# Two-layer modulated trunk with gated linear attention, Fourier mixing and convolutional feed-forward

A Trainium2 kernel in Tile, and a series of changes to it. Each change is traced through the code, then its result is given.

The kernel carries eight row blocks of 128 channels by 1152 tokens through a gated linear attention layer, a feed-forward, a Fourier mixing layer, a second feed-forward and a final norm. The large projections run on TensorE as three matmuls (`mm3`) over high and low halves, as `split` makes them for weights; matrix products accumulate in PSUM and are evicted by ScalarE and VectorE; GpSimd shares the elementwise work. Large activations live in 14 `page` slots of tag `u`, small ones in tags `t` and `m3`, weights pass through `wr` and `wh`, and the folded Fourier weights go through the DRAM tiles `wprime`. A `queue` of generators, advanced by `tick`, interleaves the modulation matmuls with the main loops. The order between engines comes from tracked reads and writes of tiles, and a slot is reused only after every access to its earlier tile.

## The kernel

This version passes the check below.

~~~python
from contextlib import ExitStack, contextmanager
import numpy as np
import concourse.bass as bass
import concourse.tile as tile
from concourse import mybir
F32 = mybir.dt.float32
F32R = mybir.dt.float32r
I32 = mybir.dt.int32
U8 = mybir.dt.uint8
AF = mybir.ActivationFunctionType
ALU = mybir.AluOpType
PSUM = bass.MemoryType.PSUM
DRAM = bass.MemoryType.DRAM
P = 128
D = 1024
KT = D // P
LAT = 1024
CTX = 128
T = LAT + CTX
CH = 384
NCH = 3
FFN = 2816
NF = FFN // P
H = 4
EPS = 1e-6
TAU = 16.0
LEVELS = (64, 32, 16, 8, 4, 2, 1)
NP2 = 258 + 256
EXP_SET = "natural_log_exp_and_others"
DBG = None
def trunk(tc, a, o):
    nc = tc.nc
    V, S, G, PE = nc.vector, nc.scalar, nc.gpsimd, nc.tensor
    ctx = ExitStack()
    con = ctx.enter_context(tc.tile_pool(name="con", bufs=1))
    sb = ctx.enter_context(tc.tile_pool(name="sb", bufs=1))
    pp = ctx.enter_context(tc.tile_pool(name="pp", bufs=1, space=PSUM))
    dr = ctx.enter_context(tc.tile_pool(name="dr", bufs=1, space=DRAM))
    def page(name, dt=F32):
        return sb.tile([P, 2 * T], dt, tag="u", bufs=14, name=name)
    def t15(name, dt=F32):
        return sb.tile([P, CH], dt, tag="t", bufs=5, name=name)
    def t30(name, dt=F32):
        return sb.tile([P, 2, CH], dt, tag="m3", bufs=4, name=name)
    def mm_ps(name):
        return pp.tile([P, 512], F32, tag="mm", bufs=3, name=name)
    def at_ps(name):
        return pp.tile([P, 512], F32, tag="at", bufs=4, name=name)
    def cols(ch):
        return slice(ch * CH, (ch + 1) * CH)
    def parts(ch):
        return [(slice(0, CH), 0)] if ch < 2 else [(slice(0, LAT - 2 * CH), 0), (slice(LAT - 2 * CH, CH), 1)]
    def raw_w(src, n, name):
        raw = sb.tile([P, 1032], F32, tag="wr", bufs=2, name=name)
        nc.sync.dma_start(raw[:, :n], src)
        return raw
    def split(raw, n, name):
        hi = sb.tile([P, 1032], F32R, tag="wh", bufs=6, name=name + "h")
        lo = sb.tile([P, 1032], F32R, tag="wh", bufs=6, name=name + "l")
        S.activation(hi[:, :n], raw[:, :n], AF.Copy)
        G.tensor_tensor(lo[:, :n], raw[:, :n], hi[:, :n].bitcast(F32), op=ALU.subtract)
        return hi, lo
    def weight(src, n, name):
        with tc.high_priority():
            return split(raw_w(src, n, name), n, name)
    def mm3(ps, whl, xhl, first, last):
        (wh, wl), (xh, xl) = whl, xhl
        PE.matmul(ps, lhsT=wh, rhs=xh, start=first, stop=False)
        PE.matmul(ps, lhsT=wh, rhs=xl, start=False, stop=False)
        PE.matmul(ps, lhsT=wl, rhs=xh, start=False, stop=last)
    def const(name, shape, dt=F32, src=None):
        t = con.tile(shape, dt, name=name)
        if src is not None:
            nc.sync.dma_start(t, src)
        return t
    cs = const("cs", [P, KT, 32], src=a["cc"])
    sel = const("sel", [P, 8], src=a["sel"])
    with tc.tile_critical():
        S.activation(cs, cs, AF.Silu)
        S.preload_act_table_set(EXP_SET)
    ident = const("ident", [P, P], src=a["ident"])
    bmod = const("bmod", [P, 2, 6, 8], src=a["bmod"])
    gains = const("gains", [P, 5, KT], src=a["gains"])
    b_g = const("b_g", [P, 2, H], src=a["b_g"])
    gng = const("gng", [P, 2], src=a["gng"])
    convw = const("convw", [P, 2, 3, NF], src=a["convw"])
    convb = const("convb", [P, 2, NF], src=a["convb"])
    mask = const("mask", [P, len(LEVELS), P], U8)
    mraw = sb.tile([P, 1032], F32, tag="wr", bufs=2, name="mraw")
    nc.sync.dma_start(mraw[:, :len(LEVELS) * P], a["mask"])
    V.tensor_copy(mask.rearrange("p l i -> p (l i)"), mraw[:, :len(LEVELS) * P])
    nones = const("nones", [P, P])
    V.memset(nones, -1.0)
    o256 = const("o256", [P, P])
    V.memset(o256, 1.0 / 256.0)
    mean = const("mean", [P, 2])
    V.memset(mean, 1.0 / D)
    epsc = const("epsc", [P, 1])
    V.memset(epsc, EPS)
    reset = const("reset", [P, CH])
    V.memset(reset, 1.0)
    V.memset(reset.rearrange("p (c i) -> p c i", i=P)[:, :, 0:1], 0.0)
    modT = const("modT", [P, 2, 6, 8, 2])
    scA = const("scA", [P, 4, 8, 2])
    def mod_steps(l, js, get):
        for j in js:
            ps = pp.tile([P, 256], F32, tag="md", bufs=1, name=f"mod{l}{j}")
            for k in range(KT):
                w = get(l, j, k)
                for g in range(4):
                    PE.matmul(ps[32 * g:32 * g + 32, :], lhsT=cs[:, k, :], rhs=w[:, g * 256:(g + 1) * 256],
                              start=(k == 0), stop=(k == KT - 1), tile_position=(0, 32 * g))
                yield
            row = t15(f"mrow{l}{j}")
            S.activation(row[:, :256], ps, AF.Copy)
            pt = pp.tile([P, 256], F32, tag="md", bufs=1, name=f"modt{l}{j}")
            for h in range(2):
                PE.matmul(pt[:, h * 8:h * 8 + 8], lhsT=row[:, h * P:(h + 1) * P], rhs=sel, start=True, stop=True)
            bv = bmod[:, l, j, :].rearrange("p (g s) -> p g s", s=2)[:, :, :, None].to_broadcast([P, 4, 2, 2])
            V.tensor_tensor(modT[:, l, j].rearrange("p (g s) c -> p g s c", s=2),
                            pt[:, :16].rearrange("p (s g c) -> p g s c", s=2, g=4), bv, op=ALU.add)
            yield
    def mod_tile(l, j, k):
        w = sb.tile([P, D], F32, tag="wm", bufs=1, name=f"wm{l}{j}{k}")
        nc.sync.dma_start(w, a["wmod"][l, j, k])
        return w
    queue = []
    def tick(n=1):
        for _ in range(n):
            while queue:
                try:
                    next(queue[0])
                    break
                except StopIteration:
                    queue.pop(0)
    def finish():
        while queue:
            tick()
    @contextmanager
    def later(n):
        tc.cur_priority = tc.cur_priority + n
        yield
        tc.cur_priority = tc.cur_priority - n
    def scale_of(i, l, j):
        V.scalar_tensor_tensor(scA[:, i], modT[:, l, j], 1.0, gains[:, i, :, None].to_broadcast([P, 8, 2]),
                               op0=ALU.add, op1=ALU.mult)
        return lambda m, c: scA[:, i, m, c:c + 1]
    def vec(l, j):
        return lambda m, c: modT[:, l, j, m, c:c + 1]
    def rstd(X, ch):
        acc = t15(f"acc{ch}")
        for m in range(KT):
            if m == 0:
                S.activation(acc, X(m, ch), AF.Square)
            else:
                sq = t15(f"sq{ch}")
                S.activation(sq, X(m, ch), AF.Square)
                V.tensor_tensor(acc, acc, sq, op=ALU.add)
        ps = at_ps(f"var{ch}")
        for c in range(3):
            PE.matmul(ps[:, 2 * c:2 * c + 2], lhsT=acc[:, c * P:(c + 1) * P], rhs=mean, start=True, stop=True)
        v = sb.tile([P, 3, 4], F32, tag="nw", bufs=2, name=f"nw{ch}")
        half, y, w = (v[:, :, i] for i in range(3))
        V.tensor_scalar(w, ps[:, :6].rearrange("p (c two) -> p c two", two=2)[:, :, 0], EPS, None, op0=ALU.add)
        V.tensor_scalar(half, w, 0.5, None, op0=ALU.mult)
        V.tensor_scalar(y.bitcast(I32), w.bitcast(I32), 1, None, op0=ALU.logical_shift_right)
        V.tensor_scalar(y.bitcast(I32), y.bitcast(I32), -1, 0x5F3759DF, op0=ALU.mult, op1=ALU.add)
        for _ in range(3):
            V.tensor_tensor(w, y, y, op=ALU.mult)
            V.tensor_tensor(w, w, half, op=ALU.mult)
            V.scalar_tensor_tensor(y, w, -1.5, y, op0=ALU.add, op1=ALU.mult)
        dg = t15(f"dg{ch}")
        V.tensor_tensor(dg.rearrange("p (c i) -> p c i", c=3), ident[:, None, :].to_broadcast([P, 3, P]),
                        y[:, :, None].to_broadcast([P, 3, P]), op=ALU.mult)
        pr = at_ps(f"rstd{ch}")
        PE.matmul(pr[:, :CH], lhsT=nones, rhs=dg, start=True, stop=True)
        return pr
    def norm_split(X, ch, A, B, Hp):
        pr = rstd(X, ch)
        prs = t15(f"prs{ch}")
        S.activation(prs, pr[:, :CH], AF.Copy)
        for m in range(KT):
            hi, lo = Hp[m][:, ch * CH:(ch + 1) * CH], Hp[m][:, T + ch * CH:T + (ch + 1) * CH]
            u = t30(f"u{ch}")
            if m in (2, 5, 7):
                G.tensor_tensor(u[:, 0], X(m, ch), prs, op=ALU.mult)
                for s, c in parts(ch):
                    S.activation(hi[:, s], u[:, 0, s], AF.Identity, bias=B(m, c), scale=A(m, c))
                    S.activation(u[:, 1, s], u[:, 0, s], AF.Identity, bias=B(m, c), scale=A(m, c))
                G.tensor_tensor(lo, u[:, 1], hi.bitcast(F32), op=ALU.subtract)
                continue
            for s, c in parts(ch):
                V.scalar_tensor_tensor(u[:, 0, s], X(m, ch)[:, s], A(m, c), pr[:, s], op0=ALU.mult, op1=ALU.mult)
                S.activation(hi[:, s], u[:, 0, s], AF.Identity, bias=B(m, c))
                V.scalar_tensor_tensor(lo[:, s], u[:, 0, s], B(m, c), hi[:, s].bitcast(F32),
                                       op0=ALU.add, op1=ALU.subtract)
    def xpages(name):
        pages = [page(f"{name}{i}") for i in range(4)]
        def X(m, ch):
            return pages[m // 2][:, (m % 2) * T + ch * CH:(m % 2) * T + (ch + 1) * CH]
        def whole(m):
            return pages[m // 2][:, (m % 2) * T:(m % 2) * T + T]
        return pages, X, whole
    def load_x(pages, src):
        for i in range(4):
            nc.sync.dma_start(pages[i].rearrange("p (m t) -> p m t", m=2),
                              src[2 * i:2 * i + 2].rearrange("m p t -> p m t"))
    def hcol(Hp, k, ch):
        return Hp[k][:, ch * CH:(ch + 1) * CH], Hp[k][:, T + ch * CH:T + (ch + 1) * CH]
    xp, X, _ = xpages("x")
    load_x(xp, a["xT"])
    def first_tiles(l, j, k):
        if k % 2 == 0:
            w = page(f"wm{j}{k}")
            nc.sync.dma_start(w[:, :2048].rearrange("p (k n) -> p k n", k=2),
                              a["wmod"][l, j, k:k + 2].rearrange("k p n -> p k n"))
            first_tiles.w = w
        return first_tiles.w[:, (k % 2) * 1024:(k % 2 + 1) * 1024]
    queue.append(mod_steps(0, (1, 0), first_tiles))
    finish()
    queue.append(mod_steps(0, (2, 3, 4, 5), mod_tile))
    Hp = [page(f"h{k}", F32R) for k in range(KT)]
    A, B = scale_of(0, 0, 1), vec(0, 0)
    for ch in range(NCH):
        norm_split(X, ch, A, B, Hp)
    W3 = sb.tile([P, 2, 512], F32R, tag="w4", bufs=1, name="W3")[:96]
    w3r = sb.tile([P, 1032], F32, tag="wr", bufs=2, name="w3r")
    nc.sync.dma_start(w3r[:96, :1024], a["wg2"])
    w3f = W3.rearrange("p z n -> p (z n)")
    S.activation(w3f, w3r[:96, :1024], AF.Copy)
    V.tensor_tensor(w3f[64:96], w3r[64:96, :1024], w3f[64:96].bitcast(F32), op=ALU.subtract)
    def proj(whl, evict, n=P, name="pj"):
        for ch in range(NCH):
            ps = mm_ps(f"{name}{ch}")
            for k in range(KT):
                mm3(ps[:n, :CH], [w[:, k * n:(k + 1) * n] for w in whl], hcol(Hp, k, ch), k == 0, k == KT - 1)
            evict(ch, ps)
            tick()
    G3 = sb.tile([P, T], F32R, tag="g4", bufs=1, name="G3")[:96]
    def ev_glr(ch, ps):
        S.activation(G3[:, cols(ch)], ps[:96, :CH], AF.Copy)
        V.tensor_tensor(G3[32:64, cols(ch)], ps[32:64, :CH], G3[32:64, cols(ch)].bitcast(F32), op=ALU.subtract)
    proj(weight(a["wglr"], KT * 96, "wglr"), ev_glr, n=96, name="glr")
    ot_dram = [dr.tile([2, P, T], F32, name=f"ot{h}") for h in range(3)]
    FB = T
    def gla_qk(h):
        qk = page(f"qk{h}")
        proj(weight(a["wqkvr"][h, 1], 1024, f"wk{h}"),
             lambda ch, ps: V.tensor_copy(qk[:, cols(ch)], ps[:, :CH]), name="pk")
        proj(weight(a["wqkvr"][h, 0], 1024, f"wq{h}"),
             lambda ch, ps: S.activation(qk[:, T + ch * CH:T + (ch + 1) * CH], ps[:, :CH], AF.Copy,
                                         scale=float(P) ** -0.5), name="pq")
        return qk
    def gla_gates(h):
        bb = page(f"bb{h}")
        for ch in range(NCH):
            for z in range(2):
                ps = mm_ps(f"lg{z}")
                PE.matmul(ps[:, :CH], lhsT=W3[:, z, h * P:(h + 1) * P], rhs=G3[:, cols(ch)], start=True, stop=True)
                e, m = t15("ge"), t15("gm")
                bias = b_g[:, z, h:h + 1]
                S.activation(e, ps[:, :CH], AF.Abs, bias=bias)
                V.tensor_scalar(m, ps[:, :CH], bias, 0.0, op0=ALU.add, op1=ALU.min)
                S.activation(e, e, AF.Exp, scale=-1.0)
                S.activation(e, e, AF.Ln, bias=1.0)
                V.tensor_tensor(m, m, e, op=ALU.subtract)
                out = bb[:, z * FB + ch * CH:z * FB + (ch + 1) * CH]
                if z == 0:
                    V.tensor_tensor_scan(out, reset, m, 0.0, op0=ALU.mult, op1=ALU.add)
                else:
                    V.tensor_tensor_scan(out[:, ::-1], reset, m[:, ::-1], 0.0, op0=ALU.mult, op1=ALU.add)
        return bb
    def gla_v(h):
        v = page(f"v{h}")
        whl = [weight(a["wqkvr"][h, 2 + i], 1024, f"wv{h}{i}") for i in range(2)]
        for c in range(9):
            ps = mm_ps(f"pv{c}")
            for k in range(KT):
                wh, wl = (w[:, (k % 4) * 256:(k % 4) * 256 + 256] for w in whl[k // 4])
                xh, xl = Hp[k][:, c * P:(c + 1) * P], Hp[k][:, T + c * P:T + (c + 1) * P]
                mm3(ps[:, :256], (xh, xl), (wh, wl), k == 0, k == KT - 1)
            S.activation(v[:, c * 256:(c + 1) * 256], ps[:, :256], AF.Copy)
            if c % 3 == 2:
                tick()
        return v
    def gla_r(h):
        r = page(f"r{h}")
        for i in range(2):
            proj(weight(a["wqkvr"][h, 4 + i], 1024, f"wr{h}{i}"),
                 lambda ch, ps: S.activation(r[:, i * T + ch * CH:i * T + (ch + 1) * CH], ps[:, :CH], AF.Copy),
                 name="pr")
        with tc.tile_critical():
            S.activation(r, r, AF.Silu)
            S.preload_act_table_set(EXP_SET)
        return r
    def view(t, off, *dims):
        return bass.AP(tensor=t.tensor, offset=t.offset + off, ap=[list(t.ap[0]), *[list(d) for d in dims]])
    def new_state(z, h, ps):
        st = sb.tile([P, 256], F32, tag="sb", bufs=4, name="ns")
        V.tensor_copy(st, ps[:, :256])
        nc.sync.dma_start(o["state"][z, h], st)
    def khat(qk, bb, z, cg):
        e = t15("ke")
        ref = view(bb, z * FB + cg * CH + (P - 1 if z == 0 else 0), [P, 3], [0, P])
        b = bb[:, z * FB + cg * CH:z * FB + (cg + 1) * CH]
        V.tensor_tensor(e.rearrange("p (c i) -> p c i", i=P), ref, b.rearrange("p (c i) -> p c i", i=P), op=ALU.subtract)
        S.activation(e, e, AF.Exp, scale=1.0 / TAU)
        G.tensor_tensor(e, e, qk[:, cols(cg)], op=ALU.mult)
        ps = at_ps("kt")
        for c in range(3):
            PE.transpose(ps[:, c * P:(c + 1) * P], e[:, c * P:(c + 1) * P], ident)
        kt = sb.tile([P, CH], F32, tag="kt", bufs=2, name="kt")
        S.activation(kt, ps[:, :CH], AF.Copy)
        return kt
    def kv(kt, v, c):
        ps = at_ps("kv")
        PE.matmul(ps[:, :256], lhsT=kt[:, (c % 3) * P:(c % 3 + 1) * P], rhs=v[:, c * 256:(c + 1) * 256],
                  start=True, stop=True)
        return ps
    def attention(h, qk, bb, v, r):
        dec = sb.tile([P, 2, 9], F32, tag="dec", bufs=2, name="dec")
        S.activation(dec, view(bb, P - 1, [FB - P + 1, 2], [P, 9]), AF.Exp, scale=1.0 / TAU)
        sf = page(f"sf{h}")
        nc.sync.dma_start(sf[:, :256], a["state"][0, h])
        for cg in range(3):
            kt = khat(qk, bb, 0, cg)
            for c in range(3 * cg, 3 * cg + 3):
                if c == 7:
                    continue
                ps = kv(kt, v, c)
                if c == 8:
                    new_state(0, h, ps)
                else:
                    V.scalar_tensor_tensor(sf[:, (c + 1) * 256:(c + 2) * 256], sf[:, c * 256:(c + 1) * 256],
                                           dec[:, 0, c:c + 1], ps[:, :256], op0=ALU.mult, op1=ALU.add)
        s_b = sb.tile([P, 256], F32, tag="sb", bufs=4, name="sb")
        nc.sync.dma_start(s_b, a["state"][1, h])
        sbs = {7: s_b}
        for cg in (2, 1, 0):
            kt = khat(qk, bb, 1, cg)
            for c in range(3 * cg + 2, 3 * cg - 1, -1):
                if c == 0:
                    continue
                ps = kv(kt, v, c)
                if c == 8:
                    new_state(1, h, ps)
                else:
                    s_n = sb.tile([P, 256], F32, tag="sb", bufs=4, name="sb")
                    V.scalar_tensor_tensor(s_n, sbs[c], dec[:, 1, c:c + 1], ps[:, :256], op0=ALU.mult, op1=ALU.add)
                    sbs[c - 1] = s_n
            att = t15("A")
            ps = at_ps("lv")
            for c in range(3):
                s = cg * CH + c * P
                PE.matmul(ps[:, c * P:(c + 1) * P], lhsT=qk[:, s:s + P], rhs=qk[:, T + s:T + s + P], start=True, stop=True)
            S.activation(att, ps[:, :CH], AF.Copy, scale=2.0)
            for li, s in enumerate(LEVELS):
                nb = CH // (2 * s)
                base = cg * CH
                e = t30("le")
                ref = view(bb, base + s - 1, [2 * s, nb], [FB + 1, 2], [0, s])
                if s > 1:
                    G.tensor_tensor(view(e, 0, [2 * s, nb], [s, 2], [1, s]), ref,
                                    view(bb, base, [2 * s, nb], [FB + s, 2], [1, s]), op=ALU.subtract)
                V.tensor_tensor(view(e, CH + s, [2 * s, nb], [-s, 2], [1, s]),
                                view(bb, base + s, [2 * s, nb], [FB - s, 2], [1, s]), ref, op=ALU.subtract)
                if s > 1:
                    S.activation(e, e, AF.Exp, scale=1.0 / TAU)
                    G.tensor_tensor(e[:, 0], e[:, 0], qk[:, base:base + CH], op=ALU.mult)
                    kk, kb = e, 0
                else:
                    S.activation(e[:, 1], e[:, 1], AF.Exp, scale=1.0 / TAU)
                    kk, kb = qk, base
                V.tensor_tensor(e[:, 1], e[:, 1], qk[:, T + base:T + base + CH], op=ALU.mult)
                ps = at_ps("lv")
                for c in range(3):
                    PE.matmul(ps[:, c * P:(c + 1) * P], lhsT=view(kk, kb + c * P, [1, P]),
                              rhs=e[:, 1, c * P:(c + 1) * P], start=True, stop=True)
                V.copy_predicated(att.rearrange("p (c i) -> p c i", i=P),
                                  mask[:, li, None, :].to_broadcast([P, 3, P]),
                                  ps[:, :CH].rearrange("p (c i) -> p c i", i=P))
            qb = t30("qb")
            S.activation(qb, view(bb, cg * CH, [FB, 2], [1, CH]), AF.Exp, scale=1.0 / TAU)
            V.tensor_tensor(qb, qb, view(qk, T + cg * CH, [0, 2], [1, CH]), op=ALU.mult)
            po = [at_ps(f"o{d}") for d in range(2)]
            for d in range(2):
                for c in range(3):
                    cc = 3 * cg + c
                    out = po[d][:, c * P:(c + 1) * P]
                    PE.matmul(out, lhsT=v[:, cc * 256 + d * P:cc * 256 + (d + 1) * P], rhs=att[:, c * P:(c + 1) * P],
                              start=True, stop=(cc == 8))
                    if cc < 8:
                        PE.matmul(out, lhsT=sf[:, cc * 256 + d * P:cc * 256 + (d + 1) * P],
                                  rhs=qb[:, 0, c * P:(c + 1) * P], start=False, stop=False)
                        PE.matmul(out, lhsT=sbs[cc][:, d * P:(d + 1) * P],
                                  rhs=qb[:, 1, c * P:(c + 1) * P], start=False, stop=True)
            sq0, sq1 = t15("os0"), t15("os1")
            S.activation(sq0, po[0][:, :CH], AF.Square)
            S.activation(sq1, po[1][:, :CH], AF.Square)
            V.tensor_tensor(sq0, sq0, sq1, op=ALU.add)
            ps = at_ps("ov")
            PE.matmul(ps[:, :CH], lhsT=o256, rhs=sq0, start=True, stop=True)
            S.activation(sq1, ps[:, :CH], AF.Ln, bias=epsc[:, 0:1])
            S.activation(sq1, sq1, AF.Exp, scale=-0.5)
            for d in range(2):
                o1 = t15("o1")
                V.scalar_tensor_tensor(o1, po[d][:, :CH], gng[:, d:d + 1], sq1, op0=ALU.mult, op1=ALU.mult)
                rv = r[:, d * T + cg * CH:d * T + (cg + 1) * CH]
                if h < 3:
                    V.tensor_tensor(rv, o1, rv, op=ALU.mult)
                else:
                    V.tensor_tensor(o1, o1, rv, op=ALU.mult)
                    split_ot(3, d, cg, o1)
        if h < 3:
            nc.sync.dma_start(ot_dram[h].rearrange("d p t -> p d t"), r.rearrange("p (d t) -> p d t", d=2))
    ots = {}
    def split_ot(h, d, cg, src):
        if (h, d) not in ots:
            ots[h, d] = page(f"ot{h}{d}", F32R)
        hi = ots[h, d][:, cols(cg)]
        lo = ots[h, d][:, T + cg * CH:T + (cg + 1) * CH]
        S.activation(hi, src, AF.Copy)
        V.tensor_tensor(lo, src, hi.bitcast(F32), op=ALU.subtract)
    def load_ot(h):
        for cg in range(3):
            raw = t30("otr")
            nc.sync.dma_start(raw, ot_dram[h][:, :, cols(cg)].rearrange("d p t -> p d t"))
            for d in range(2):
                split_ot(h, d, cg, raw[:, d])
    def w_out(hs, X):
        gate = vec(0, 2)
        for m2 in range(4):
            whl = weight(a["gwo"][hs[0] // 2, m2], 1024, f"wo{hs[0]}{m2}")
            for mi in range(2):
                m = 2 * m2 + mi
                for ch in range(NCH):
                    ps = mm_ps(f"wo{ch}")
                    for k in range(4):
                        q = mi * 512 + k * P
                        t = ots[hs[k // 2], k % 2]
                        mm3(ps[:, :CH], [w[:, q:q + P] for w in whl],
                            (t[:, cols(ch)], t[:, T + ch * CH:T + (ch + 1) * CH]), k == 0, k == 3)
                    for s, c in parts(ch):
                        x = X(m, ch)[:, s]
                        V.scalar_tensor_tensor(x, ps[:, s], gate(m, c), x, op0=ALU.mult, op1=ALU.add)
    qk, bb = gla_qk(0), gla_gates(0)
    v = gla_v(0)
    for h in range(H):
        with later(400):
            r = gla_r(h)
        attention(h, qk, bb, v, r)
        if h < 3:
            qk, bb = gla_qk(h + 1), gla_gates(h + 1)
            v = gla_v(h + 1)
    finish()
    xp, X, Xw = xpages("x1")
    load_x(xp, a["xT"])
    load_ot(0)
    load_ot(1)
    w_out((0, 1), X)
    load_ot(2)
    w_out((2, 3), X)
    if DBG:
        DBG("gla", tc, X)
    wprime = [dr.tile([KT, P, NP2], F32, name=f"wp{i}") for i in range(2)]
    def fold_weights(pair):
        cl = sb.tile([P, T], F32R, tag="g4", bufs=1, name=f"dc{pair}")
        raw = raw_w(a["dft_c"], 516, f"dcr{pair}")
        S.activation(cl[:, :516], raw[:, :516], AF.Copy)
        G.tensor_tensor(cl[:, 516:1032], raw[:, :516], cl[:, :516].bitcast(F32), op=ALU.subtract)
        for gg in range(2):
            ws = [weight(a["fwinT"][2 * pair + gg, i], 1024, f"fw{pair}{gg}{i}") for i in range(2)]
            for f in range(KT):
                ps = mm_ps(f"wp{f}")
                for i in range(2):
                    mm3(ps[:, :258], [w[:, f * P:(f + 1) * P] for w in ws[i]],
                        (cl[:, i * 258:(i + 1) * 258], cl[:, 516 + i * 258:516 + (i + 1) * 258]), i == 0, i == 1)
                t = t15(f"wpt{f}")
                S.activation(t[:, :258], ps[:, :258], AF.Copy)
                wp = wprime[pair][f]
                nc.sync.dma_start(wp[:, gg * P:(gg + 1) * P], t[:, 0:P])
                nc.sync.dma_start(wp[:, 256 + gg:257 + gg], t[:, P:P + 1])
                nc.sync.dma_start(wp[:, 258 + gg * P:258 + (gg + 1) * P], t[:, 130:258])
    def ffn(l, X):
        Hp = [page(f"fh{l}{k}", F32R) for k in range(KT)]
        A, B = scale_of(2 * l + 1, l, 4), vec(l, 3)
        for ch in range(NCH):
            norm_split(X, ch, A, B, Hp)
        gate = vec(l, 5)
        for fb in range(0, NF, 2):
            if l == 0 and fb == NF - 4:
                finish()
                fold_weights(0)
            hid, wds = [], []
            for f in (fb, fb + 1):
                hd = page(f"hid{l}{f % 2}", F32R)
                hid.append(hd)
                wa = weight(a["wup"][l, f, 0], 1024, f"wa{l}_{f}")
                wg = weight(a["wup"][l, f, 1], 1024, f"wg{l}_{f}")
                w0, w1, w2 = (convw[:, l, i, f:f + 1] for i in range(3))
                for ch in range(NCH):
                    pa, pg = mm_ps("pa"), mm_ps("pg")
                    for w, ps in ((wa, pa), (wg, pg)):
                        for k in range(KT):
                            mm3(ps[:, :CH], [x[:, k * P:(k + 1) * P] for x in w], hcol(Hp, k, ch), k == 0, k == KT - 1)
                    t = t15("cv")
                    S.activation(t, pa[:, :CH], AF.Identity, bias=convb[:, l, f:f + 1], scale=w1)
                    av = pa[:, :CH].rearrange("p (r i) -> p r i", i=64)
                    tv = t.rearrange("p (r i) -> p r i", i=64)
                    V.scalar_tensor_tensor(tv[:, :, 1:], av[:, :, :-1], w0, tv[:, :, 1:], op0=ALU.mult, op1=ALU.add)
                    V.scalar_tensor_tensor(tv[:, :, :-1], av[:, :, 1:], w2, tv[:, :, :-1], op0=ALU.mult, op1=ALU.add)
                    if ch == 2:
                        b = LAT - 2 * CH + 64
                        V.scalar_tensor_tensor(t[:, b:b + 1], pa[:, b - 1:b], w0, t[:, b:b + 1], op0=ALU.mult, op1=ALU.add)
                        V.scalar_tensor_tensor(t[:, b - 1:b], pa[:, b:b + 1], w2, t[:, b - 1:b], op0=ALU.mult, op1=ALU.add)
                    S.activation(t, t, AF.Silu)
                    V.tensor_tensor(t, t, pg[:, :CH], op=ALU.mult)
                    hi, lo = hd[:, cols(ch)], hd[:, T + ch * CH:T + (ch + 1) * CH]
                    S.activation(hi, t, AF.Copy)
                    V.tensor_tensor(lo, t, hi.bitcast(F32), op=ALU.subtract)
                    tick()
            wds = [weight(a["wdn"][l, f], 1024, f"wd{l}_{f}") for f in (fb, fb + 1)]
            for ch in range(NCH):
                for m in range(KT):
                    ps = at_ps("pd")
                    for i in range(2):
                        mm3(ps[:, :CH], [x[:, m * P:(m + 1) * P] for x in wds[i]],
                            (hid[i][:, cols(ch)], hid[i][:, T + ch * CH:T + (ch + 1) * CH]), i == 0, i == 1)
                    for s, c in parts(ch):
                        x = X(m, ch)[:, s]
                        V.scalar_tensor_tensor(x, ps[:, s], gate(m, c), x, op0=ALU.mult, op1=ALU.add)
    queue.append(mod_steps(1, range(6), mod_tile))
    ffn(0, X)
    if DBG:
        DBG("ffn0", tc, X)
    xs_dram = dr.tile([KT, P, T], F32, name="xs")
    A, B = scale_of(2, 1, 1), vec(1, 0)
    hp = [page(f"fn{i}") for i in range(4)]
    prs = [rstd(X, ch) for ch in range(NCH)]
    fold_weights(1)
    for i in range(4):
        nc.sync.dma_start(xs_dram[2 * i:2 * i + 2].rearrange("m p t -> p m t"), xp[i].rearrange("p (m t) -> p m t", m=2))
    fp = []
    b4 = const("b4", [P, KT])
    V.tensor_scalar(b4, modT[:, 1, 0, :, 0], 4.0, None, op0=ALU.mult)
    for m in range(KT):
        u = hp[m // 2][:, (m % 2) * T:(m % 2) * T + T]
        for ch in range(NCH):
            for s, c in parts(ch):
                V.scalar_tensor_tensor(u[:, cols(ch)][:, s], X(m, ch)[:, s], A(m, c), prs[ch][:, s],
                                       op0=ALU.mult, op1=ALU.mult)
        f = page(f"fo{m}", F32R)
        d, s, w, w2 = (t30(x).rearrange("p a b -> p (a b)") for x in ("fd", "fs", "fw", "fw2"))
        V.tensor_tensor(d[:, :512], u[:, 0:512], u[:, 512:1024], op=ALU.subtract)
        G.tensor_tensor(s[:, :512], u[:, 0:512], u[:, 512:1024], op=ALU.add)
        V.tensor_tensor(w[:, 1:256], d[:, 1:256], d[:, 257:512][:, ::-1], op=ALU.subtract)
        S.activation(w[:, 0:1], d[:, 0:1], AF.Copy)
        G.tensor_tensor(w2[:, 0:255], d[:, 1:256], d[:, 257:512][:, ::-1], op=ALU.add)
        S.activation(w2[:, 255:256], d[:, 256:257], AF.Copy)
        V.tensor_tensor(d[:, 512:768], s[:, 0:256], s[:, 256:512], op=ALU.subtract)
        G.tensor_tensor(w[:, 384:640], s[:, 0:256], s[:, 256:512], op=ALU.add)
        V.tensor_tensor(w[:, 257:384], d[:, 513:640], d[:, 641:768][:, ::-1], op=ALU.subtract)
        S.activation(w[:, 256:257], d[:, 512:513], AF.Copy)
        G.tensor_tensor(w2[:, 256:383], d[:, 513:640], d[:, 641:768][:, ::-1], op=ALU.add)
        S.activation(w2[:, 383:384], d[:, 640:641], AF.Copy)
        S.activation(w[:, 384:640], w[:, 384:640], AF.Identity, bias=b4[:, m:m + 1])
        S.activation(w[:, 640:768], u[:, LAT:T], AF.Identity, bias=B(m, 1))
        S.activation(f[:, :768], w, AF.Copy)
        V.tensor_tensor(f[:, T:T + 768], w, f[:, :768].bitcast(F32), op=ALU.subtract)
        S.activation(f[:, 768:T], w2[:, :CH], AF.Copy)
        G.tensor_tensor(f[:, T + 768:2 * T], w2[:, :CH], f[:, 768:T].bitcast(F32), op=ALU.subtract)
        fp.append(f)
    cos_rows = [0, 128, 256, 384, 512, 640]
    sin_rows = [768, 896, 1024, 384, 512, 640]
    nyq = sb.tile([P, T], F32R, tag="g4", bufs=1, name="nyq")
    V.memset(nyq.bitcast(F32), 0.0)
    nyq = nyq.rearrange("p (i j r) -> p i j r", i=6, j=2)
    pqs = []
    for pr_ in range(2):
        dat = [page(f"dat{i}", F32R) for i in range(3)]
        def dv(tt, typ, lohi, g):
            off = (tt % 2) * 1024 + typ * 512 + lohi * 256 + g * P
            return dat[tt // 2][:, off:off + P]
        for typ in range(2):
            rows = (cos_rows, sin_rows)[typ]
            n = (258, 256)[typ]
            pss = [(mm_ps if i < 3 else at_ps)(f"st{i}") for i in range(6)]
            for k2 in range(4):
                src = wprime[pr_][2 * k2:2 * k2 + 2, :, typ * 258:typ * 258 + n].rearrange("k p n -> p k n")
                with tc.high_priority():
                    raw = sb.tile([P, 1032], F32, tag="wr", bufs=2, name="wpr")
                    nc.sync.dma_start(raw[:, :2 * n].rearrange("p (k n) -> p k n", k=2), src)
                    whl = split(raw, 2 * n, "wp")
                for kk in range(2):
                    k = 2 * k2 + kk
                    for i in range(6):
                        mm3(pss[i][:, :n], (fp[k][:, rows[i]:rows[i] + P], fp[k][:, T + rows[i]:T + rows[i] + P]),
                            [w[:, kk * n:(kk + 1) * n] for w in whl], k == 0, k == KT - 1)
            for i in range(6):
                off = (i % 2) * 1024 + typ * 512
                hi, lo = dat[i // 2][:, off:off + 256], dat[i // 2][:, off + 256:off + 512]
                S.activation(hi, pss[i][:, :256], AF.Copy)
                V.tensor_tensor(lo, pss[i][:, :256], hi.bitcast(F32), op=ALU.subtract)
                if typ == 0:
                    src = pss[i][:, None, 256:258].to_broadcast([P, 3, 2])
                    nv = [nyq[:, i, j].rearrange("p (r c) -> p r c", r=3)[:, :, 2 * pr_:2 * pr_ + 2] for j in range(2)]
                    V.tensor_copy(nv[0], src)
                    V.tensor_tensor(nv[1], src, nv[0].bitcast(F32), op=ALU.subtract)
        pq = [page(f"pq{pr_}{i}", F32R) for i in range(3)]
        pqs.append(pq)
        def pqv(pq, g, typ, hl, half):
            i = (g * 2 + typ) * 4 + hl * 2 + half
            return pq[i // 6][:, (i % 6) * CH:(i % 6 + 1) * CH]
        t2 = weight(a["dft_t"][2][:, :512], 512, f"dt2{pr_}")
        for half in range(2):
            tw = weight(a["dft_t"][half], 1024, f"dt{half}{pr_}")
            for typ in range(2):
                units = [((0, 1), tw, typ * 512, 256, 0), ((2,), t2, typ * 128, 128, 256)] if half == 0 else \
                        [((3, 4), tw, typ * 512, 256, 0), ((5,), t2, 256 + typ * 128, 128, 256)]
                todo = [(g, None) for g in range(2)]
                if typ == 0 and pr_ == 1:
                    todo.append((None, "nyq"))
                for g, ny in todo:
                    ps = mm_ps("s3")
                    mm_n = 96 if ny else P
                    for tts, w, wo, n, off in units:
                        for ti, tt in enumerate(tts):
                            st = (nyq[:, tt, 0], nyq[:, tt, 1]) if ny else (dv(tt, typ, 0, g), dv(tt, typ, 1, g))
                            mv = [x[:, wo + ti * n:wo + (ti + 1) * n] for x in w]
                            mm3(ps[:mm_n, off:off + n], st, mv, ti == 0, ti == len(tts) - 1)
                    if ny:
                        n3 = t15(f"n3{half}", F32R)[:96]
                        S.activation(n3, ps[:96, :CH], AF.Copy)
                        V.tensor_tensor(n3[32:64], ps[32:64, :CH], n3[32:64].bitcast(F32), op=ALU.subtract)
                        pqs.append(n3)
                    else:
                        hi, lo = pqv(pq, g, typ, 0, half), pqv(pq, g, typ, 1, half)
                        S.activation(hi, ps[:, :CH], AF.Copy)
                        V.tensor_tensor(lo, ps[:, :CH], hi.bitcast(F32), op=ALU.subtract)
    n3s = pqs[2:]
    xp, X, Xw = xpages("x2")
    load_x(xp, xs_dram)
    gate = vec(1, 2)
    wny = sb.tile([P, D], F32R, tag="w4", bufs=1, name="wny")[:96]
    raw = sb.tile([P, 1032], F32, tag="wr", bufs=2, name="wnyr")
    nc.sync.dma_start(raw[:96, :D], a["wonyq"])
    S.activation(wny, raw[:96, :D], AF.Copy)
    V.tensor_tensor(wny[64:96], raw[64:96, :D], wny[64:96].bitcast(F32), op=ALU.subtract)
    row0 = const("row0", [P, 1], src=a["row0"])
    for m in range(KT):
        with tc.high_priority():
            raw = raw_w(a["fwo"][m], 1024, f"fo{m}")
            whl = [sb.tile([P, 1032], F32R, tag="wh", bufs=6, name=f"fw{i}") for i in range(2)]
            for typ in range(2):
                sums = t30("fsum").rearrange("p a b -> p (a b)")[:, :512]
                if typ == 0:
                    V.scalar_tensor_tensor(sums, raw[:, 512:1024], row0, raw[:, :512], op0=ALU.mult, op1=ALU.add)
                else:
                    V.tensor_tensor(sums, raw[:, :512], raw[:, 512:1024], op=ALU.subtract)
                hi, lo = (w[:, typ * 512:typ * 512 + 512] for w in whl)
                S.activation(hi, sums, AF.Copy)
                G.tensor_tensor(lo, sums, hi.bitcast(F32), op=ALU.subtract)
        psA, psB = mm_ps("psA"), mm_ps("psB")
        ps2 = mm_ps("ps2")
        for typ, ps in ((0, psA), (1, psB)):
            for g in range(4):
                wv = [w[:, typ * 512 + g * P:typ * 512 + (g + 1) * P] for w in whl]
                pq = pqs[g // 2]
                mm3(ps[:, :CH], wv, (pqv(pq, g % 2, typ, 0, 0), pqv(pq, g % 2, typ, 1, 0)), g == 0, g == 3 and typ == 1)
                mm3(ps2[:, :CH], wv, (pqv(pq, g % 2, typ, 0, 1), pqv(pq, g % 2, typ, 1, 1)), g == 0 and typ == 0, False)
        PE.matmul(psA[:, :CH], lhsT=wny[:, m * P:(m + 1) * P], rhs=n3s[0], start=False, stop=True)
        PE.matmul(ps2[:, :CH], lhsT=wny[:, m * P:(m + 1) * P], rhs=n3s[1], start=False, stop=True)
        x = Xw(m)
        gb = t15("gb")
        S.activation(gb, psB[:, :CH], AF.Copy, scale=gate(m, 0))
        for off, n, s0, step in ((0, 256, 1, 2), (256, 128, 2, 4)):
            near = view(x, s0, [step, n])
            far = view(x, LAT - s0, [-step, n])
            V.scalar_tensor_tensor(near, psA[:, off:off + n], gate(m, 0), near, op0=ALU.mult, op1=ALU.add)
            V.scalar_tensor_tensor(far, psA[:, off:off + n], gate(m, 0), far, op0=ALU.mult, op1=ALU.add)
            V.tensor_tensor(near, near, gb[:, off:off + n], op=ALU.add)
            V.tensor_tensor(far, far, gb[:, off:off + n], op=ALU.subtract)
        z4 = view(x, 0, [4, 256])
        V.scalar_tensor_tensor(z4, ps2[:, :256], gate(m, 0), z4, op0=ALU.mult, op1=ALU.add)
        xc = x[:, LAT:T]
        V.scalar_tensor_tensor(xc, ps2[:, 256:CH], gate(m, 1), xc, op0=ALU.mult, op1=ALU.add)
    if DBG:
        DBG("fnet", tc, X)
    ffn(1, X)
    for ch in range(NCH):
        pr = rstd(X, ch)
        for m in range(KT):
            x = X(m, ch)
            V.scalar_tensor_tensor(x, x, gains[:, 4, m:m + 1], pr[:, :CH], op0=ALU.mult, op1=ALU.mult)
            if m % 2:
                nc.sync.dma_start(o["yT"][m - 1:m + 1, :, cols(ch)].rearrange("m p t -> p m t"),
                                  view(xp[m // 2], ch * CH, [T, 2], [1, CH]))
    ctx.close()
def _levels():
    i = np.arange(P)
    out = np.zeros((P, len(LEVELS), P), np.float32)
    for n, s in enumerate(LEVELS):
        b = i // (2 * s)
        h = (i // s) % 2
        out[:, n] = (b[:, None] == b[None]) & (h[:, None] != h[None])
    return out
def _dft():
    n = np.arange(256, dtype=np.int64)
    k = np.arange(129, dtype=np.int64)
    c = np.zeros((256, 258))
    c[:, :129] = np.cos(2 * np.pi * ((n[:, None] * k) % 256) / 256)
    c[:, 130:] = np.sin(2 * np.pi * ((n[:, None] * k[:128]) % 256) / 256)
    dft_c = c.reshape(2, P, 258).transpose(1, 0, 2).reshape(P, 516)
    def cs(l, lp, L):
        ang = 2 * np.pi * ((l[:, None] * lp[None]) % L) / L
        return np.cos(ang), -np.sin(ang)
    def lay(x):
        return x.reshape(-1, P, x.shape[1]).transpose(1, 0, 2).reshape(P, -1)
    s = 1.0 / np.sqrt(1024.0 * 256.0)
    j256, j128 = np.arange(256, dtype=np.int64), np.arange(128, dtype=np.int64)
    t = np.zeros((3, P, 1024))
    t[0, :, :512] = lay(cs(j256, 2 * j256 + 1, 1024)[0]) * s
    t[0, :, 512:] = lay(cs(j256 + 1, 2 * j256 + 1, 1024)[1]) * s
    c0 = cs(j256, j256, 256)
    t[1, :, :512], t[1, :, 512:] = lay(c0[0]) * s, lay(c0[1]) * s
    t[2, :, 0:128] = cs(j128, 2 * j128 + 1, 512)[0] * s
    t[2, :, 128:256] = cs(j128 + 1, 2 * j128 + 1, 512)[1] * s
    cx = cs(j128, j128, 128)
    sc = 1.0 / np.sqrt(128.0 * 256.0)
    t[2, :, 256:384], t[2, :, 384:512] = cx[0] * sc, cx[1] * sc
    return dft_c.astype(np.float32), t.astype(np.float32)
def layouts(i):
    i = {k: np.asarray(v) for k, v in i.items()}
    z = np.zeros
    r = {}
    r["xT"] = np.concatenate([i["x_sample"][0], i["x_prompt"][0]]).T.reshape(KT, P, T)
    cc = z((P, KT, 32), np.float32)
    cc[:, :, 0] = i["c"][0].reshape(KT, P).T
    cc[:, :, 1] = i["c_ctx"].reshape(KT, P).T
    r["cc"] = cc
    sel = z((P, 8), np.float32)
    for g in range(4):
        for c in range(2):
            sel[32 * g + c, 2 * g + c] = 1
    r["sel"] = sel
    r["ident"] = np.eye(P, dtype=np.float32)
    r["bmod"] = i["b_mod"].reshape(2, 6, 8, P).transpose(3, 0, 1, 2)
    gains = np.stack([i["norm_mix_g"][0], i["norm_ffn_g"][0], i["norm_mix_g"][1], i["norm_ffn_g"][1], i["final_norm_g"]])
    r["gains"] = gains.reshape(5, KT, P).transpose(2, 0, 1)
    r["b_g"] = i["gla_b_g"][0].reshape(2, H, P).transpose(2, 0, 1)
    r["gng"] = i["gla_norm_g"][0].reshape(2, P).T
    r["convw"] = i["ffn_conv_w"].reshape(2, 3, NF, P).transpose(3, 0, 1, 2)
    r["convb"] = i["ffn_conv_b"].reshape(2, NF, P).transpose(2, 0, 1)
    r["mask"] = _levels().reshape(P, -1)
    r["wmod"] = i["w_mod"].reshape(2, KT, P, 6, D).transpose(0, 3, 1, 2, 4)
    w = i["gla_w_in"][0]
    def kmaj(x):
        return x.reshape(KT, P, -1).transpose(1, 0, 2).reshape(P, -1)
    tiles = z((H, 6, P, 1024), np.float32)
    for h in range(H):
        tiles[h, 0] = kmaj(w[:, h * P:(h + 1) * P])
        tiles[h, 1] = kmaj(w[:, 512 + h * P:512 + (h + 1) * P])
        v = kmaj(w[:, 1024 + h * 256:1024 + (h + 1) * 256])
        tiles[h, 2], tiles[h, 3] = v[:, :1024], v[:, 1024:]
        for d in range(2):
            q = 2048 + h * 256 + d * P
            tiles[h, 4 + d] = kmaj(w[:, q:q + P])
    r["wqkvr"] = tiles
    r["wglr"] = kmaj(np.concatenate([w[:, 3072:]] * 3, axis=1))
    wg = z((32, 2, 512), np.float32)
    wg[:16, 0], wg[16:, 1] = i["gla_w_g2"][0, 0], i["gla_w_g2"][0, 1]
    r["wg2"] = np.concatenate([wg.reshape(32, 1024)] * 3)
    r["state"] = i["state_gla"][0, 0]
    r["gwo"] = i["gla_w_o"][0].reshape(2, 4, P, 4, 2, P).transpose(0, 3, 2, 4, 1, 5).reshape(2, 4, P, 1024)
    r["wup"] = i["ffn_w_up"].reshape(2, KT, P, 2, NF, P).transpose(0, 4, 3, 2, 1, 5).reshape(2, NF, 2, P, 1024)
    r["wdn"] = i["ffn_w_down"].reshape(2, NF, P, D)
    r["fwinT"] = i["fnet_w_in"][0].T.reshape(4, 2, P, D)
    wo = i["fnet_w_o"][0].reshape(4, 256, D)
    lo, hi = wo[:, :P], wo[:, (256 - np.arange(P)) % 256]
    hi = hi.copy()
    hi[:, 0] = wo[:, P]
    r["fwo"] = np.stack([lo, hi]).reshape(2, 4, P, KT, P).transpose(3, 2, 0, 1, 4).reshape(KT, P, 1024)
    ny = z((32, D), np.float32)
    ny[:4] = wo[:, P]
    r["wonyq"] = np.concatenate([ny] * 3)
    row0 = np.ones((P, 1), np.float32)
    row0[0] = 0
    r["row0"] = row0
    r["dft_c"], r["dft_t"] = _dft()
    return {k: np.ascontiguousarray(v) for k, v in r.items()}
_OUTS = {"yT": (KT, P, T), "state": (2, H, P, 256)}
def build(arrays):
    import concourse.bacc as bacc
    nc = bacc.Bacc("TRN2", target_bir_lowering=False, num_devices=1)
    ins = {n: nc.dram_tensor(f"in_{n}", x.shape, mybir.dt.from_np(x.dtype), kind="ExternalInput").ap()
           for n, x in arrays.items()}
    outs = {n: nc.dram_tensor(f"out_{n}", s, F32, kind="ExternalOutput").ap() for n, s in _OUTS.items()}
    with tile.TileContext(nc) as tc:
        trunk(tc, ins, outs)
    return nc
def kernel(**inputs):
    from concourse.bass_utils import run_bass_kernel_spmd
    arrays = layouts(inputs)
    nc = build(arrays)
    r = run_bass_kernel_spmd(nc, [{f"in_{n}": x for n, x in arrays.items()}], core_ids=[0])
    y = r.results[0]["out_yT"].reshape(D, T).T
    st = r.results[0]["out_state"].reshape(1, 1, 2, H, P, 256)
    return (np.ascontiguousarray(y[LAT:]).reshape(1, CTX, D), np.ascontiguousarray(y[:LAT]).reshape(1, LAT, D), np.ascontiguousarray(st))
~~~

## The check

Each version is built for the chip and then run in the instruction-level simulator with its race detector on. The run must end, and the outputs must be finite and agree with the reference within bounds. A version can fail by a data race (a PSUM bank conflict among them), a semaphore race, a deadlock, NaN or inf, wrong values, a read of memory that it has not written, or a refusal by the build. The simulator fills memory that was never written with NaN and refuses most reads of bytes that still belong to an earlier tile. Tile gives a tile its slot at its first write; tiles of one tag take their slots in the order in which the code first writes them, while other ready work may be reordered; a deadlock over slots is found when the kernel is built.

## Change 1, to the kernel above

~~~diff
--- before.py
+++ after.py
@@ -690,11 +690,9 @@
     for ch in range(NCH):
         pr = rstd(X, ch)
         for m in range(KT):
-            x = X(m, ch)
-            V.scalar_tensor_tensor(x, x, gains[:, 4, m:m + 1], pr[:, :CH], op0=ALU.mult, op1=ALU.mult)
-            if m % 2:
-                nc.sync.dma_start(o["yT"][m - 1:m + 1, :, cols(ch)].rearrange("m p t -> p m t"),
-                                  view(xp[m // 2], ch * CH, [T, 2], [1, CH]))
+            u = t15("y")
+            V.scalar_tensor_tensor(u, X(m, ch), gains[:, 4, m:m + 1], pr[:, :CH], op0=ALU.mult, op1=ALU.mult)
+            nc.sync.dma_start(o["yT"][m, :, cols(ch)], u)
     ctx.close()
 def _levels():
     i = np.arange(P)
~~~

The final norm now writes each scaled block into a fresh `t15("y")` tile and stores it with one DMA per `m`, instead of scaling `X` in place and storing pairs of blocks. Two things are to be checked: whether each `u` keeps its slot of tag `t` until its DMA has read it, and whether the DMAs into `o["yT"]` together cover every `m` and `cols(ch)` once.

`t15` draws on tag `t` with `bufs=5`. For each `ch` the tag's tiles are first written in the order `acc`, seven `sq`, `dg`, eight `u`. `acc` is released by the three `mean` matmuls, each `sq` by its add into `acc`, `dg` by the `nones` matmul, and each `u` by the DMA that stores it. Every one of these accesses needs only tiles written earlier in that list, and the most that must live together is two, `acc` and one `sq`. Two fit in five slots, so no wait closes. The DMA is the last access of `u`, so its slot passes on only after the store has read it.

The store `nc.sync.dma_start(o["yT"][m, :, cols(ch)], u)` runs for 8 values of `m` and 3 of `ch`. `cols` gives columns 0–383, 384–767 and 768–1151, so 24 blocks of 128 × 384 cover the output shape `(KT, P, T)` once each, with no overlap. This loop now only reads `X`, and `rstd(X, ch)` still sees the unscaled block.

Verdict: it passes the check.

Result: the version passed the check.

## Change 2, to the kernel above

~~~diff
--- before.py
+++ after.py
@@ -68,6 +68,11 @@
         PE.matmul(ps, lhsT=wh, rhs=xh, start=first, stop=False)
         PE.matmul(ps, lhsT=wh, rhs=xl, start=False, stop=False)
         PE.matmul(ps, lhsT=wl, rhs=xh, start=False, stop=last)
+    def silu_then_exp(t):
+        with tc.high_priority():
+            ins = S.activation(t, t, AF.Silu)
+            with tc.issue_after(ins.ins):
+                S.preload_act_table_set(EXP_SET)
     def const(name, shape, dt=F32, src=None):
         t = con.tile(shape, dt, name=name)
         if src is not None:
@@ -75,9 +80,7 @@
         return t
     cs = const("cs", [P, KT, 32], src=a["cc"])
     sel = const("sel", [P, 8], src=a["sel"])
-    with tc.tile_critical():
-        S.activation(cs, cs, AF.Silu)
-        S.preload_act_table_set(EXP_SET)
+    S.activation(cs, cs, AF.Silu)
     ident = const("ident", [P, P], src=a["ident"])
     bmod = const("bmod", [P, 2, 6, 8], src=a["bmod"])
     gains = const("gains", [P, 5, KT], src=a["gains"])
~~~

The Silu on `cs` leaves its critical section and loses the `EXP_SET` preload after it, and a helper `silu_then_exp`, not yet called, is defined. Two things are to be checked: whether every later `S.activation` runs with a table set that holds its function, and whether the matmuls in `mod_steps` read `cs` only after the Silu has written it.

`S.preload_act_table_set(EXP_SET)` states when a set is fetched; no activation names it as an operand. The line `S.activation(t, t, AF.Silu)` in `ffn` already stands among Identity and Copy activations with no preload around it. The Trainium skill, on the page "ScalarE: Activation LUTs", says that a compiler pass puts a table load ahead of every activation that needs one. The first Exp and Ln, in `gla_gates`, therefore get their own loads. The helper `silu_then_exp` is not called and emits nothing.

`cs` is written by the DMA in `const`, then read and written in place by the Silu, then read as `lhsT=cs[:, k, :]`. Tracked accesses order the Silu after the DMA, and each matmul after the Silu's write. That dependency belongs to the tile, not to the critical section. No later line writes `cs`, so all 384 of these matmuls (12 pairs of `l` and `j`, 8 `k`, 4 `g`) read activated values.

Verdict: it passes the check.

Result: the version passed the check.

## Change 3, to the kernel above

~~~diff
--- before.py
+++ after.py
@@ -488,9 +488,6 @@
             norm_split(X, ch, A, B, Hp)
         gate = vec(l, 5)
         for fb in range(0, NF, 2):
-            if l == 0 and fb == NF - 4:
-                finish()
-                fold_weights(0)
             hid, wds = [], []
             for f in (fb, fb + 1):
                 hd = page(f"hid{l}{f % 2}", F32R)
~~~

The block in `ffn` that called `finish()` and `fold_weights(0)` near the end of the first layer is removed. Two things are to be checked: whether all of `modT` for layer 1 is written before `scale_of(2, 1, 1)` and `vec(1, 0)` use it, and whether `wprime[0]` is written before the `pr_` loop loads it.

`finish()` after the attention loop empties `queue`, and `queue.append(mod_steps(1, range(6), mod_tile))` stands before `ffn(0, X)`. Each `j` yields eight times in its `k` loop and once after writing `modT[:, l, j]`, which makes 54 steps. `ffn` calls `tick()` once per `f` and `ch`, so 22 × 3 = 66 times. The 54th call, at `f` = 17 and `ch` = 2, passes the last write of `modT`. Layer 1 is complete before `scale_of(2, 1, 1)`.

The only writers of `wprime[pair]` are the three `nc.sync.dma_start(wp[...` lines inside `fold_weights(pair)`. With the block gone, one call remains, `fold_weights(1)`, and it fills `wprime[1]` alone.

The `pr_` loop starts at 0. With `typ` = 0 and `k2` = 0, `src` is `wprime[pr_][0:2, :, 0:258]`, so the load into `raw` reads 2 × 128 × 258 elements with no earlier write. No dependency holds it back, and every element is NaN in the simulator. A chip would feed stale DRAM bytes into the mixing matmuls.

Verdict: it produces NaN or inf.

Result: the version produced NaN or inf.

~~~text
NonfiniteError: wp0_6132 has 66048 nan elements, 100%
~~~

## Change 4, to the kernel above

~~~diff
--- before.py
+++ after.py
@@ -464,10 +464,10 @@
         DBG("gla", tc, X)
     wprime = [dr.tile([KT, P, NP2], F32, name=f"wp{i}") for i in range(2)]
     def fold_weights(pair):
-        cl = sb.tile([P, T], F32R, tag="g4", bufs=1, name=f"dc{pair}")
+        cl = sb.tile([P, 1032], F32R, tag="dc", bufs=1, name=f"dc{pair}")
         raw = raw_w(a["dft_c"], 516, f"dcr{pair}")
         S.activation(cl[:, :516], raw[:, :516], AF.Copy)
-        G.tensor_tensor(cl[:, 516:1032], raw[:, :516], cl[:, :516].bitcast(F32), op=ALU.subtract)
+        G.tensor_tensor(cl[:, 516:], raw[:, :516], cl[:, :516].bitcast(F32), op=ALU.subtract)
         for gg in range(2):
             ws = [weight(a["fwinT"][2 * pair + gg, i], 1024, f"fw{pair}{gg}{i}") for i in range(2)]
             for f in range(KT):
~~~

The tile `cl` in `fold_weights` moves from tag `g4` to a new tag `dc` with one buffer of 1032 columns. Two things are to be checked: whether the `sb` and `con` pools still fit in a partition of SBUF with the slot of `dc` added, and whether the second `cl` takes that slot only after the first pair's matmuls have read it.

`sb` holds the sum of its tags, each times `bufs`. In bytes per partition: `u` 14 × 9216, `t` 5 × 1536, `m3` 4 × 3072, `wr` 2 × 4128, `wh` 6 × 4128, `wm` 4096, `w4` 4096, `g4` 4608, `sb` 4 × 1024, `kt` 2 × 1536, and, padded to 32 bytes, `nw` 2 × 64 and `dec` 2 × 96. That is 202304. Tag `dc` adds 1032 × 4 = 4128, giving 206432. `g4` does not shrink, because `G3` and `nyq` still need `[P, T]` there.

The constants in `con`, from `cs` to `row0`, add up to 7520 bytes with the same padding. The Trainium skill, page "SBUF — State Buffer", leaves about 208 KiB, or 212992 bytes, of a partition after the descriptor scratch. Less 7520, that is about 205400, about 1000 less than `sb` now asks.

The reuse of `dc` is sound: the second `cl` is first written in `fold_weights(1)` and waits for the first pair's matmuls. The pool has no room, so the build cannot place `sb`.

Verdict: the build refuses it.

Result: the version was refused by the build.

~~~text
ValueError: Not enough space for pool "sb" with 201.59375 kb per partition, max_allocated=0 in MemoryType.SB. There was 200.5 kb per partition left
  Pool allocated at kernel.py:36
  line 804, in kernel: nc = build(arrays)
  line 799, in build: trunk(tc, ins, outs)
  line 698, in trunk: ctx.close()
~~~

## Change 5, on top of change 2

~~~diff
--- before.py
+++ after.py
@@ -80,7 +80,9 @@
         return t
     cs = const("cs", [P, KT, 32], src=a["cc"])
     sel = const("sel", [P, 8], src=a["sel"])
-    S.activation(cs, cs, AF.Silu)
+    with tc.tile_critical():
+        S.activation(cs, cs, AF.Silu)
+        S.preload_act_table_set(EXP_SET)
     ident = const("ident", [P, P], src=a["ident"])
     bmod = const("bmod", [P, 2, 6, 8], src=a["bmod"])
     gains = const("gains", [P, 5, KT], src=a["gains"])
@@ -292,9 +294,7 @@
             proj(weight(a["wqkvr"][h, 4 + i], 1024, f"wr{h}{i}"),
                  lambda ch, ps: S.activation(r[:, i * T + ch * CH:i * T + (ch + 1) * CH], ps[:, :CH], AF.Copy),
                  name="pr")
-        with tc.tile_critical():
-            S.activation(r, r, AF.Silu)
-            S.preload_act_table_set(EXP_SET)
+        silu_then_exp(r)
         return r
     def view(t, off, *dims):
         return bass.AP(tensor=t.tensor, offset=t.offset + off, ap=[list(t.ap[0]), *[list(d) for d in dims]])
~~~

The critical section around the Silu on `cs` returns, and the one around the Silu on `r` in `gla_r` is replaced by `silu_then_exp`, which uses high priority and `issue_after`. Two things are to be checked: whether every Exp and Ln scheduled near the Silu runs with a table set that holds it, and whether the Silu follows all evictions into `r` and precedes `attention`'s reads.

`silu_then_exp` traces the Silu and then the preload inside `tc.issue_after(ins.ins)`, which adds an edge placing the preload behind the Silu on ScalarE. Without the critical section, an Exp or Ln from `attention` or `gla_gates` can be scheduled between the two. By the Trainium skill, page "ScalarE: Activation LUTs", the compiler back end puts a load before every activation that needs one, so such an Exp gets its own set. The preload's set holds both exp and ln, and an activation after it that needs another set gets its own load.

`r` has 2304 columns. The evictions write `r[:, i * T + ch * CH:i * T + (ch + 1) * CH]` for two `i` and three `ch`, six blocks of 384 that fill it. The Silu reads all 2304 columns, so it depends on all six writes; `tc.high_priority()` ranks ready instructions and removes no dependency. In `attention` the six `rv` slices are read by `V.tensor_tensor`, each a read after the Silu's write. The store into `ot_dram[h]` reads `r` after those products.

Verdict: it passes the check.

Result: the version passed the check.

## Change 6, on top of change 1

~~~diff
--- before.py
+++ after.py
@@ -462,25 +462,6 @@
     w_out((2, 3), X)
     if DBG:
         DBG("gla", tc, X)
-    wprime = [dr.tile([KT, P, NP2], F32, name=f"wp{i}") for i in range(2)]
-    def fold_weights(pair):
-        cl = sb.tile([P, T], F32R, tag="g4", bufs=1, name=f"dc{pair}")
-        raw = raw_w(a["dft_c"], 516, f"dcr{pair}")
-        S.activation(cl[:, :516], raw[:, :516], AF.Copy)
-        G.tensor_tensor(cl[:, 516:1032], raw[:, :516], cl[:, :516].bitcast(F32), op=ALU.subtract)
-        for gg in range(2):
-            ws = [weight(a["fwinT"][2 * pair + gg, i], 1024, f"fw{pair}{gg}{i}") for i in range(2)]
-            for f in range(KT):
-                ps = mm_ps(f"wp{f}")
-                for i in range(2):
-                    mm3(ps[:, :258], [w[:, f * P:(f + 1) * P] for w in ws[i]],
-                        (cl[:, i * 258:(i + 1) * 258], cl[:, 516 + i * 258:516 + (i + 1) * 258]), i == 0, i == 1)
-                t = t15(f"wpt{f}")
-                S.activation(t[:, :258], ps[:, :258], AF.Copy)
-                wp = wprime[pair][f]
-                nc.sync.dma_start(wp[:, gg * P:(gg + 1) * P], t[:, 0:P])
-                nc.sync.dma_start(wp[:, 256 + gg:257 + gg], t[:, P:P + 1])
-                nc.sync.dma_start(wp[:, 258 + gg * P:258 + (gg + 1) * P], t[:, 130:258])
     def ffn(l, X):
         Hp = [page(f"fh{l}{k}", F32R) for k in range(KT)]
         A, B = scale_of(2 * l + 1, l, 4), vec(l, 3)
@@ -488,9 +469,6 @@
             norm_split(X, ch, A, B, Hp)
         gate = vec(l, 5)
         for fb in range(0, NF, 2):
-            if l == 0 and fb == NF - 4:
-                finish()
-                fold_weights(0)
             hid, wds = [], []
             for f in (fb, fb + 1):
                 hd = page(f"hid{l}{f % 2}", F32R)
@@ -533,42 +511,66 @@
     ffn(0, X)
     if DBG:
         DBG("ffn0", tc, X)
+    wprime = [dr.tile([KT, P, NP2], F32, name=f"wp{i}") for i in range(2)]
+    def fold_weights():
+        csh, csl = None, None
+        for g in range(4):
+            if g % 2 == 0:
+                raw = raw_w(a["dft_c"], 516, f"dc{g}")
+                cl = sb.tile([P, 1032], F32R, tag="wh", bufs=6, name=f"dcs{g}")
+                S.activation(cl[:, :516], raw[:, :516], AF.Copy)
+                G.tensor_tensor(cl[:, 516:], raw[:, :516], cl[:, :516].bitcast(F32), op=ALU.subtract)
+            ws = [split(raw_w(a["fwinT"][g, i], 1024, f"fw{g}{i}"), 1024, f"fw{g}{i}") for i in range(2)]
+            for f in range(KT):
+                ps = mm_ps(f"wp{f}")
+                for i in range(2):
+                    mm3(ps[:, :258], [w[:, f * P:(f + 1) * P] for w in ws[i]],
+                        (cl[:, i * 258:(i + 1) * 258], cl[:, 516 + i * 258:516 + (i + 1) * 258]), i == 0, i == 1)
+                t = t15(f"wpt{f}")
+                V.tensor_copy(t[:, :258], ps[:, :258])
+                gg = g % 2
+                wp = wprime[g // 2][f]
+                nc.sync.dma_start(wp[:, gg * P:(gg + 1) * P], t[:, 0:P])
+                nc.sync.dma_start(wp[:, 256 + gg:257 + gg], t[:, P:P + 1])
+                nc.sync.dma_start(wp[:, 258 + gg * P:258 + (gg + 1) * P], t[:, 130:258])
+    finish()
+    fold_weights()
     xs_dram = dr.tile([KT, P, T], F32, name="xs")
     A, B = scale_of(2, 1, 1), vec(1, 0)
     hp = [page(f"fn{i}") for i in range(4)]
-    prs = [rstd(X, ch) for ch in range(NCH)]
-    fold_weights(1)
+    for ch in range(NCH):
+        pr = rstd(X, ch)
+        for m in range(KT):
+            hv = hp[m // 2][:, (m % 2) * T + ch * CH:(m % 2) * T + (ch + 1) * CH]
+            for s, c in parts(ch):
+                V.scalar_tensor_tensor(hv[:, s], X(m, ch)[:, s], A(m, c), pr[:, s], op0=ALU.mult, op1=ALU.mult)
+                S.activation(hv[:, s], hv[:, s], AF.Identity, bias=B(m, c))
     for i in range(4):
         nc.sync.dma_start(xs_dram[2 * i:2 * i + 2].rearrange("m p t -> p m t"), xp[i].rearrange("p (m t) -> p m t", m=2))
     fp = []
-    b4 = const("b4", [P, KT])
-    V.tensor_scalar(b4, modT[:, 1, 0, :, 0], 4.0, None, op0=ALU.mult)
     for m in range(KT):
         u = hp[m // 2][:, (m % 2) * T:(m % 2) * T + T]
-        for ch in range(NCH):
-            for s, c in parts(ch):
-                V.scalar_tensor_tensor(u[:, cols(ch)][:, s], X(m, ch)[:, s], A(m, c), prs[ch][:, s],
-                                       op0=ALU.mult, op1=ALU.mult)
         f = page(f"fo{m}", F32R)
-        d, s, w, w2 = (t30(x).rearrange("p a b -> p (a b)") for x in ("fd", "fs", "fw", "fw2"))
+        d, s = t30("fd"), t30("fs")
+        d, s = (x.rearrange("p a b -> p (a b)") for x in (d, s))
         V.tensor_tensor(d[:, :512], u[:, 0:512], u[:, 512:1024], op=ALU.subtract)
         G.tensor_tensor(s[:, :512], u[:, 0:512], u[:, 512:1024], op=ALU.add)
+        w, w2 = t30("fw"), t30("fw2")
+        w, w2 = (x.rearrange("p a b -> p (a b)") for x in (w, w2))
+        V.tensor_copy(w[:, 0:1], d[:, 0:1])
         V.tensor_tensor(w[:, 1:256], d[:, 1:256], d[:, 257:512][:, ::-1], op=ALU.subtract)
-        S.activation(w[:, 0:1], d[:, 0:1], AF.Copy)
-        G.tensor_tensor(w2[:, 0:255], d[:, 1:256], d[:, 257:512][:, ::-1], op=ALU.add)
-        S.activation(w2[:, 255:256], d[:, 256:257], AF.Copy)
         V.tensor_tensor(d[:, 512:768], s[:, 0:256], s[:, 256:512], op=ALU.subtract)
-        G.tensor_tensor(w[:, 384:640], s[:, 0:256], s[:, 256:512], op=ALU.add)
+        V.tensor_copy(w[:, 256:257], d[:, 512:513])
         V.tensor_tensor(w[:, 257:384], d[:, 513:640], d[:, 641:768][:, ::-1], op=ALU.subtract)
-        S.activation(w[:, 256:257], d[:, 512:513], AF.Copy)
-        G.tensor_tensor(w2[:, 256:383], d[:, 513:640], d[:, 641:768][:, ::-1], op=ALU.add)
-        S.activation(w2[:, 383:384], d[:, 640:641], AF.Copy)
-        S.activation(w[:, 384:640], w[:, 384:640], AF.Identity, bias=b4[:, m:m + 1])
-        S.activation(w[:, 640:768], u[:, LAT:T], AF.Identity, bias=B(m, 1))
-        S.activation(f[:, :768], w, AF.Copy)
-        V.tensor_tensor(f[:, T:T + 768], w, f[:, :768].bitcast(F32), op=ALU.subtract)
-        S.activation(f[:, 768:T], w2[:, :CH], AF.Copy)
-        G.tensor_tensor(f[:, T + 768:2 * T], w2[:, :CH], f[:, 768:T].bitcast(F32), op=ALU.subtract)
+        V.tensor_tensor(w[:, 384:640], s[:, 0:256], s[:, 256:512], op=ALU.add)
+        G.tensor_copy(w[:, 640:768], u[:, LAT:T])
+        V.tensor_tensor(w2[:, 0:255], d[:, 1:256], d[:, 257:512][:, ::-1], op=ALU.add)
+        V.tensor_copy(w2[:, 255:256], d[:, 256:257])
+        V.tensor_tensor(w2[:, 256:383], d[:, 513:640], d[:, 641:768][:, ::-1], op=ALU.add)
+        V.tensor_copy(w2[:, 383:384], d[:, 640:641])
+        for src, n, off in ((w, 768, 0), (w2, 384, 768)):
+            S.activation(f[:, off:off + n], src[:, :n], AF.Copy)
+            V.tensor_tensor(f[:, T + off:T + off + n], src[:, :n], f[:, off:off + n].bitcast(F32), op=ALU.subtract)
         fp.append(f)
     cos_rows = [0, 128, 256, 384, 512, 640]
     sin_rows = [768, 896, 1024, 384, 512, 640]
~~~

Weight folding moves into one pass after `ffn(0, X)` with `cl` in tag `wh`, and the norm bias is applied in `hp` instead of through `b4`. Two things are to be checked: whether six `wh` slots can hold `cl` through two groups of split weights without a circular wait, and whether `f` receives the same bias terms in every row block as before.

Tag `wh` has six slots. The order of first writes is `cl`, four tiles for `g` = 0, four for `g` = 1, the second `cl`, then two more fours. `cl` and the first four take five slots, and one tile of `g` = 1 takes the sixth. The rest of `g` = 1 waits for the matmuls of `g` = 0, which read only `cl` and their own four tiles, all resident. Then `cl` and four tiles of `g` = 1 hold five, and the new `cl` takes the sixth. The matmuls of `g` = 1 have all their inputs, finish, and release five slots for `g` = 2. No wait closes.

In the version it starts from, `f` receives `b4`, four times `B(m, 0)`, in `w[:, 384:640]` and `B(m, 1)` in `w[:, 640:768]`. Now `hv` adds `B(m, 0)` on columns 0–1023 and `B(m, 1)` on 1024–1151. The subtraction into `d[:, :512]`, and `s[:, 0:256]` minus `s[:, 256:512]`, cancel the bias. Adding the halves of `s` sums four copies, and `G.tensor_copy` carries `B(m, 1)`. Every block keeps its terms.

Verdict: it passes the check.

Result: the version passed the check.

## Change 7, on top of change 6

~~~diff
--- before.py
+++ after.py
@@ -177,22 +177,13 @@
         return pr
     def norm_split(X, ch, A, B, Hp):
         pr = rstd(X, ch)
-        prs = t15(f"prs{ch}")
-        S.activation(prs, pr[:, :CH], AF.Copy)
         for m in range(KT):
             hi, lo = Hp[m][:, ch * CH:(ch + 1) * CH], Hp[m][:, T + ch * CH:T + (ch + 1) * CH]
-            u = t30(f"u{ch}")
-            if m in (2, 5, 7):
-                G.tensor_tensor(u[:, 0], X(m, ch), prs, op=ALU.mult)
-                for s, c in parts(ch):
-                    S.activation(hi[:, s], u[:, 0, s], AF.Identity, bias=B(m, c), scale=A(m, c))
-                    S.activation(u[:, 1, s], u[:, 0, s], AF.Identity, bias=B(m, c), scale=A(m, c))
-                G.tensor_tensor(lo, u[:, 1], hi.bitcast(F32), op=ALU.subtract)
-                continue
+            u = t15(f"u{ch}")
             for s, c in parts(ch):
-                V.scalar_tensor_tensor(u[:, 0, s], X(m, ch)[:, s], A(m, c), pr[:, s], op0=ALU.mult, op1=ALU.mult)
-                S.activation(hi[:, s], u[:, 0, s], AF.Identity, bias=B(m, c))
-                V.scalar_tensor_tensor(lo[:, s], u[:, 0, s], B(m, c), hi[:, s].bitcast(F32),
+                V.scalar_tensor_tensor(u[:, s], X(m, ch)[:, s], A(m, c), pr[:, s], op0=ALU.mult, op1=ALU.mult)
+                S.activation(hi[:, s], u[:, s], AF.Identity, bias=B(m, c))
+                V.scalar_tensor_tensor(lo[:, s], u[:, s], B(m, c), hi[:, s].bitcast(F32),
                                        op0=ALU.add, op1=ALU.subtract)
     def xpages(name):
         pages = [page(f"{name}{i}") for i in range(4)]
~~~

`norm_split` now handles all `m` on one path, with a `t15` tile `u` in place of `t30`, reading `pr` directly without the `prs` copy. Two things are to be checked: whether tag `t`'s five slots serve `u` together with `acc`, `sq`, `dg` and `mrow` without a circular wait, and whether `pr` keeps its PSUM slot until the last `m` has read it.

Per `ch`, tag `t` sees `acc`, seven `sq`, `dg` and eight `u`, first written in that order into five slots. Each `sq` ends with its add, `acc` with three matmuls on `mean`, `dg` with the matmul on `nones`, and each `u` with the `lo` line. All of these need only earlier tiles of the tag, and two at once, `acc` and `sq`, is the most required. `mod_steps` writes `mrow`, whose last readers are the two `sel` matmuls into `pt`; `norm_split` calls no `tick`, so no `mrow` stands inside its sequence. Two fit in five slots, so no wait closes.

`pr` comes from `at_ps`, tag `at`, with four slots. Each `ch` takes two, the variance sums and `pr`. The reads of `pr` are the `V.scalar_tensor_tensor` lines into `u[:, s]`: eight for `ch` 0 and 1, sixteen for `ch` 2, where `parts` gives two slices. All are accesses of `pr`, and the slot is released after the last of them. A later variance or `rstd` tile reuses it only then, and none of those reads waits for a later `ch`.

Verdict: it passes the check.

Result: the version passed the check.
